# A change to a kernel

A Trainium2 kernel in Tile for eight cores. Each change is traced through the code before it is run; then its result is given, and at the end why.

## The inputs

From the reference program:

~~~python
D_MODEL = 1024
BATCH = 1
SEQ = 512
DEPTH = 1
LRU_WIDTH = 1024
LRU_HEADS = 16
LRU_HEAD_DIM = LRU_WIDTH // LRU_HEADS
LRU_CONV = 4
LRU_C = 8.0
HYENA_WIDTH = 1024
HYENA_ORDER = 2
HYENA_CONV = 3
FILTER_EMB = 33
FILTER_BANDS = (FILTER_EMB - 1) // 2
FILTER_HIDDEN = 64
DECAY_FAST = 0.3
DECAY_SLOW = 1.5
DECAY_TARGET = 1e-2
N_BRANCHES = 2
IN_COLS = 2 * LRU_WIDTH + (HYENA_ORDER + 1) * HYENA_WIDTH + N_BRANCHES * D_MODEL
N_EXPERTS = 16
CAPACITY_FACTOR = 2
D_FF_EXPERT = 2 * D_MODEL
EPS = 1e-6
kernel_name = "hybrid_rglru_hyena_ecmoe_encoder"
~~~

The reference program's inputs, by name, type and shape, before any split over the cores:

~~~text
x: bfloat16 [1, 512, 1024]
g_mix: bfloat16 [1, 1024]
w_in: bfloat16 [1, 1024, 7168]
conv_a_w: bfloat16 [1, 4, 1024]
conv_a_b: bfloat16 [1, 1024]
lru_w_r: bfloat16 [1, 2, 16, 64, 64]
lru_b_r: bfloat16 [1, 2, 1024]
lru_w_i: bfloat16 [1, 2, 16, 64, 64]
lru_b_i: bfloat16 [1, 2, 1024]
lru_lambda: bfloat16 [1, 2, 1024]
w_a_out: bfloat16 [1, 1024, 1024]
conv_b_w: bfloat16 [1, 3, 3072]
conv_b_b: bfloat16 [1, 3072]
filt_w1: bfloat16 [1, 33, 64]
filt_b1: bfloat16 [1, 64]
filt_w2: bfloat16 [1, 64, 64]
filt_b2: bfloat16 [1, 64]
filt_w3: bfloat16 [1, 64, 4096]
filt_freq: bfloat16 [1, 2, 64]
filt_bias: bfloat16 [1, 2, 1024]
w_b_out: bfloat16 [1, 1024, 1024]
w_o: bfloat16 [1, 1024, 1024]
g_ffn: bfloat16 [1, 1024]
w_router: bfloat16 [1, 1024, 16]
w_gate: bfloat16 [1, 16, 1024, 2048]
w_up: bfloat16 [1, 16, 1024, 2048]
w_down: bfloat16 [1, 16, 2048, 1024]
g_final: bfloat16 [1024]
~~~

## The kernel

This version passes the check below. Parts that the changes do not touch are left out, as marked.

~~~python
import math
import ml_dtypes
import numpy as np
import concourse.bass as bass
from concourse import mybir
ALL = ("core_a", "core_b", "hbm")
BF = mybir.dt.bfloat16
FH = mybir.dt.float16
F32 = mybir.dt.float32
ACT = mybir.ActivationFunctionType
ALU = mybir.AluOpType
AX = mybir.AxisListType
EPS = 1e-6
SQ = 8.0
CONTIG = "R (a b) f -> S (R a) b f"
GROUPS = [list(range(8))]
XS = 64.0
DEPTH = 3
def input_shard_spec():
    return {
        "conv_a_w": (None, None, ALL),
        "conv_a_b": (None, ALL),
# ... lines 23 to 28 left out
        "w_a_out": (None, None, ALL),
        "w_b_out": (None, None, ALL),
        "w_o": (None, None, ALL),
        "w_gate": (None, ALL, None, None),
        "w_up": (None, ALL, None, None),
        "w_down": (None, ALL, None, None),
    }
def _consts():
    n = np.arange(512)
    ph = 2.0 * np.pi * (((2 * n[:, None] + 1) * (2 * n[None, :] + 1)) % 4096) / 4096.0
    dft = np.cos(ph).reshape(4, 128, 512).transpose(1, 0, 2).reshape(128, 2048).astype(np.float16)
    ident = np.eye(128).astype(np.float16)
    identb = np.eye(128).astype(ml_dtypes.bfloat16)
    tri = (np.arange(128)[:, None] < np.arange(128)[None, :]).astype(np.float16)
    al = (np.pi * (2 * n + 1) / 2048.0).reshape(4, 128).T
    t = n.reshape(4, 128).T
    sgn = np.where(np.arange(128) % 2 == 0, 1.0, -1.0)[:, None]
    cf = np.concatenate(
        [np.cos(al) / 32.0, np.sin(al) / 32.0, -np.sin(al) / 32.0, -t / 511.0, sgn], 1
    ).astype(np.float32)
    cf2 = np.concatenate([np.eye(128), np.tile(np.arange(64)[None, :], (128, 1))], 1).astype(np.float32)
    tt = np.linspace(0.0, 1.0, 512)
    w = 2.0 * math.pi / 512 * n
    f = np.linspace(1e-4, 15, 16)
    z = np.concatenate([tt[:, None], np.cos(w[:, None] * f), -np.sin(w[:, None] * f)], 1)
    z = np.ascontiguousarray(np.concatenate([z, np.ones((512, 1))], 1).T).astype(np.float32)
    dl = np.abs(np.linspace(math.log(1e-2) / 1.5, math.log(1e-2) / 0.3, 1024)).astype(np.float32)
    eye = (np.eye(512) * XS).astype(np.float16)
    dcy = np.concatenate([-tt[:, None] * dl[None, :], -(tt + 1.0 / 511)[:, None] * dl[None, :]], 0)
    dcy = np.exp(dcy).reshape(2, 4, 128, 8, 128).transpose(3, 2, 0, 1, 4).reshape(1024, 1024).astype(np.float16)
    return dict(
        dec=dcy, dft=dft, ident=ident, identb=identb, tri=tri, cf=cf, cf2=cf2, z=z, eye=eye
    )
def kernel(tc, ins, outs):
    nc = tc.nc
    out = outs[0]
    cd = {k: nc.inline_tensor(a, name=f"cst_{k}") for k, a in _consts().items()}
    pid = nc.sync.partition_id()
    pidv = nc.vector.partition_id()
    with (
        tc.sbuf_pool(name="big", bufs=1) as bigp,
        tc.sbuf_pool(name="cst", bufs=1) as cp,
        tc.psum_pool(name="ps", bufs=8) as pp,
    ):
        def ps(shape=(128, 512), dt=F32):
            return pp.tile(list(shape), dt, name="ps")
        def big(kb, shape, dt, name):
            return bigp.tile(list(shape), dt, name=name, offset=int(kb * 1024))
        def sm(shape, dt, name):
            return cp.tile(list(shape), dt, name=name)
        S, A, P = nc.sync, nc.scalar, nc.gpsimd
        V, T = nc.vector, nc.tensor
        ET = mybir.EngineType
        with tc.manual_schedule(engines={ET.PE, ET.Activation, ET.DVE, ET.Pool, ET.SP}):
            x_sb = big(0, [128, 4, 1024], BF, "x_sb")
            xv = ins["x"][0].rearrange("(t p) d -> p t d", p=128)
            ident = sm([128, 128], FH, "ident")
            identb = sm([128, 128], BF, "identb")
            zt = big(30, [34, 512], F32, "zt")
            w1b = sm([34, 64], BF, "w1b")
            w2b = sm([65, 64], BF, "w2b")
            fqb = sm([65, 2, 64], BF, "fqb")
            prA = sm([16, 128], BF, "prA")
            prB = sm([32, 128], BF, "prB")
            cf = sm([128, 17], F32, "cf")
            pre = sm([128, 1], F32, "pre")
            zero = sm([128, 512], FH, "zero")
            tri = sm([128, 128], FH, "tri")
            iota = sm([128, 64], FH, "iota")
            cf2 = sm([128, 192], F32, "cf2")
            gfin = sm([64, 1024], BF, "gfin")
            nhalf = sm([128, 4], F32, "nhalf")
            V.memset(pre[:], 0.0)
            V.memset(zero[:], 0.0)
            V.memset(prA[:], 0.0)
            V.memset(prB[:], 0.0)
            w_in = big(16, [128, 7, 8, 128], BF, "w_in")
            wv = ins["w_in"][0].rearrange("(k p) (g c) -> p k g c", p=128, c=1024)
            def load_win(g):
                S.dma_start(out=w_in[:, g], in_=wv[:, :, g, bass.ds(pid * 128, 128)])
            own = lambda ap3: ap3[:, :, bass.ds(pid * 128, 128)]
            def warm(n):
                d = ps()
                for _ in range(n):
                    T.matmul(d[:], zero[:, 0:128], zero[:], start=True, stop=True)
            h1 = big(40, [65, 512], F32, "h1")
            h2 = big(42, [64, 513], FH, "h2")
            lwc = sm([128, 2, 2, 64], BF, "lwc")
            fb = sm([1, 256], BF, "fb")
            for t in range(4):
                S.dma_start(out=x_sb[:, t, :], in_=xv[:, t, :])
            A.dma_start(out=zt[:], in_=cd["z"][:, :])
            A.dma_start(out=w2b[0:64, :], in_=ins["filt_w2"][0])
            nc.scalar.activation(pre[:], pre[:], ACT.Sin)
            P.dma_start(out=fqb[:], in_=ins["filt_freq"][0:1].broadcast_to([65, 2, 64]))
            P.dma_start(out=w1b[0:33, :], in_=ins["filt_w1"][0])
            P.dma_start(out=w1b[33:34, :], in_=ins["filt_b1"][:, :])
            P.dma_start(out=w2b[64:65, :], in_=ins["filt_b2"][:, :])
            P.dma_start(out=ident[:], in_=cd["ident"][:, :])
            P.dma_start(out=prA[0:8, :], in_=ins["g_mix"][0].rearrange("(k p) -> k p", k=8))
            P.memset(nhalf[:], -0.5)
            P.memset(h1[64:65, :], 1.0)
            P.dma_start(out=prA[8:10, :], in_=ins["lru_lambda"][0])
            P.dma_start(out=cf[:], in_=cd["cf"][:, :])
            P.memset(h2[:, 512:513], 0.0)
            S.dma_start(
                out=prB[9:18, :],
                in_=ins["conv_b_w"][0].rearrange("k (g c) -> (k g) c", c=1024)[:, bass.ds(pid * 128, 128)],
            )
            S.dma_start(
                out=prB[18:21, :],
                in_=ins["conv_b_b"][0].rearrange("(g c) -> g c", g=3)[:, bass.ds(pid * 128, 128)],
            )
            load_win(2)
            S.dma_start(out=prB[0:4, :], in_=ins["conv_a_w"][0])
            S.dma_start(out=prB[4:5, :], in_=ins["conv_a_b"][:, :])
            S.dma_start(out=prB[5:7, :], in_=ins["lru_b_r"][0])
            S.dma_start(out=prB[7:9, :], in_=ins["lru_b_i"][0])
            load_win(0)
            w3b = sm([64, 4, 128], BF, "w3b")
            S.dma_start(out=w3b[:], in_=own(ins["filt_w3"][0].rearrange("h (q c) -> h q c", q=4)))
            dec = big(44, [128, 2, 4, 128], FH, "dec")
            S.dma_start(out=dec[:].rearrange("p d t c -> p (d t c)"), in_=cd["dec"][bass.ds(pid * 128, 128), :])
            dft = big(32, [128, 2, 4, 512], FH, "dft")
            S.dma_start(out=dft[:, 0].rearrange("p b c -> p (b c)"), in_=cd["dft"][:, :])
            for g in (3, 4, 1, 5, 6):
                load_win(g)
            wa = sm([128, 8, 128], BF, "wa")
            wb = sm([128, 8, 128], BF, "wb")
            wo = sm([128, 8, 128], BF, "wo")
            wr = sm([128, 16], BF, "wr")
            sel = sm([128, 4, 64], FH, "sel")
            for tl, nm in ((wb, "w_b_out"), (wa, "w_a_out"), (wo, "w_o")):
                S.dma_start(out=tl[:], in_=ins[nm][0].rearrange("(p k) c -> p k c", p=128))
            S.dma_start(out=wr[:], in_=ins["w_router"][0, bass.ds(pid * 128, 128), :])
            S.dma_start(
                out=sel[:], in_=cd["eye"][:, :].rearrange("(t p) c -> p t c", p=128)[:, :, bass.ds(pid * 64, 64)]
            )
            MAGIC = 12582912.0
            w1 = sm([34, 64], F32, "w1")
            w2 = sm([65, 64], F32, "w2")
            mu = [big(88, [64, 512], F32, "mu"), big(88, [64, 512], F32, "mu")]
            mv = [big(90, [64, 512], F32, "mv"), big(90, [64, 512], F32, "mv")]
            def reduce_arg(l, mps):
                V.tensor_scalar(mv[l][:], mps[:], MAGIC, MAGIC, op0=ALU.add, op1=ALU.subtract)
                V.tensor_tensor(mu[l][:], mps[:], mv[l][:], op=ALU.subtract)
            warm(9)
            V.scalar_tensor_tensor(w1[:], w1b[:], 1.0 / (2.0 * math.pi), fqb[0:34, 0], op0=ALU.mult, op1=ALU.mult)
            mp0 = ps((64, 512))
            T.matmul(mp0[:], w1[:], zt[:], start=True, stop=True)
            xnT = big(8, [128, 8, 512], FH, "xnT")
            ss = sm([128, 4], F32, "ss")
            rs = sm([128, 4], F32, "rs")
            xn = big(56, [128, 4, 1024], FH, "xn")
            jks = [big(64 + 2 * t, [128, 1024], BF, "jk") for t in range(4)]
            for t in range(3):
                nc.scalar.activation(jks[t][:], x_sb[:, t, :], ACT.Square, accum_out=ss[:, t : t + 1])
            pca = sm([128, 16], F32, "pca")
            warm(9)
            V.scalar_tensor_tensor(
                jks[3][:], x_sb[:, 3, :], 1.0, x_sb[:, 3, :], op0=ALU.mult, op1=ALU.mult, accum_out=ss[:, 3:4]
            )
            V.tensor_scalar(rs[:], ss[:], 1.0 / 1024, EPS, op0=ALU.mult, op1=ALU.add)
            P.tensor_tensor(rs[:], rs[:], nhalf[:], op=ALU.pow)
            for gi, nm in enumerate(("lru_w_r", "lru_w_i")):
                P.dma_start(out=lwc[:, gi], in_=ins[nm][0].rearrange("d h i j -> (h i) d j"))
            P.dma_start(out=fb[:], in_=ins["filt_bias"][0].rearrange("(a n) c -> a (n c)", a=1))
            V.tensor_copy(identb[:], ident[:])
            p_ps = ps((128, 16), BF)
            T.transpose(p_ps[:], prA[:], identb[0:16, 0:16])
            reduce_arg(0, mp0)
            V.scalar_tensor_tensor(w2[:], w2b[:], 1.0 / (2.0 * math.pi), fqb[:, 1], op0=ALU.mult, op1=ALU.mult)
            nc.scalar.activation(h1[0:64, :], mu[0][:], ACT.Sin, scale=6.283185)
            V.tensor_copy(pca[:], p_ps[:])
            tps = [ps((128, 2, 512), FH) for _ in range(4)]
            mp1 = ps((64, 512))
            for t in range(4):
                V.tensor_scalar(xn[:, t, :], x_sb[:, t, :], rs[:, t : t + 1], None, op0=ALU.mult)
                for k in range(8):
                    T.transpose(
                        tps[k // 2][:, k % 2, t * 128 : t * 128 + 128], xn[:, t, k * 128 : k * 128 + 128], ident[:]
                    )
                if t == 1:
                    T.matmul(mp1[:], w2[:], h1[:], start=True, stop=True)
            pc = sm([128, 32], F32, "pc")
            pb_ps = ps((128, 32), BF)
            T.transpose(pb_ps[:], prB[:], identb[0:32, 0:32])
            for k in range(8):
                if k in (2, 5, 7):
                    nc.scalar.activation(xnT[:, k, :], tps[k // 2][:, k % 2], ACT.Copy, scale=pca[:, k : k + 1])
                else:
                    V.tensor_scalar(xnT[:, k, :], tps[k // 2][:, k % 2], pca[:, k : k + 1], None, op0=ALU.mult)
                if k == 1:
# ... lines 222 to 245 left out
            def proj(g):
                p = ps()
                for k in range(8):
                    T.matmul(p[:], w_in[:, g, k, :], xnT[:, k, :], start=(k == 0), stop=(k == 7))
                return p
            def convb_mm(i):
                p = ps()
                for k in range(3):
                    T.matmul(p[:], dg[:, 4 + 3 * k + i, :], hyp[:, i, k : k + 512], start=(k == 0), stop=(k == 2))
                return p
            def convb_out(i, p, dst):
                if i == 0:
                    nc.scalar.activation(dst, p[:], ACT.Identity, bias=pc[:, 18:19])
                else:
                    nc.scalar.activation(dst, p[:], ACT.Identity, bias=cb16[:, i : i + 1], scale=1.0 / 16)
            w3v = w3b[:].rearrange("h (n d) c -> h d n c", n=2)
            pq = big(48, [128, 2, 4, 256], FH, "pq")
            def fmm(t):
                fps = ps()
                fv = fps[:].rearrange("p (d n c) -> p d n c", d=2, n=2)
                for d in range(2):
                    T.matmul(fv[:, d], h2[:, t * 128 + d : t * 128 + d + 128], w3v[:, d], start=True, stop=True)
                return fv
            def fdve(t, fv):
                hd = big(52 + 2 * (t % 2), [128, 2, 2, 128], FH, "hd")
                V.tensor_tensor(hd[:], fv, dec[:, :, t, None, :].broadcast_to([128, 2, 2, 128]), op=ALU.mult)
                hdf = hd[:].rearrange("p d n c -> p d (n c)")
                if t == 0:
                    V.tensor_tensor(hdf[0:1, 0], hdf[0:1, 0], fb[:], op=ALU.add)
                V.tensor_tensor(pq[:, 0, t, :], hdf[:, 0], hdf[:, 1], op=ALU.add)
                V.tensor_tensor(pq[:, 1, t, :], hdf[:, 1], hdf[:, 0], op=ALU.subtract)
            def s_half(t):
                V.tensor_scalar(dft[:, 1, t, :], dft[:, 0, t, ::-1], cf[:, 16:17], None, op0=ALU.mult)
# ... lines 279 to 312 left out
            def spec(f):
                kp = ps()
                for a in range(2):
                    for t in range(4):
                        T.matmul(
                            kp[:, a * 256 : a * 256 + 256],
                            dft[:, a, t, f * 128 : f * 128 + 128],
                            pq[:, a, t, :],
                            start=(t == 0),
                            stop=(t == 3),
                        )
                return kp
            def rot(f, kp):
                k1 = big(92 + 2 * (f % 2), [128, 512], F32, "k1")
                nc.scalar.activation(k1[:, 0:256], kp[:, 0:256], ACT.Copy, scale=cf[:, f : f + 1])
                nc.scalar.activation(k1[:, 256:512], kp[:, 0:256], ACT.Copy, scale=cf[:, 4 + f : 5 + f])
                V.scalar_tensor_tensor(
                    kre[:, f, :], kp[:, 256:512], cf[:, 8 + f : 9 + f], k1[:, 0:256], op0=ALU.mult, op1=ALU.add
                )
                V.scalar_tensor_tensor(
                    kim[:, f, :], kp[:, 256:512], cf[:, f : f + 1], k1[:, 256:512], op0=ALU.mult, op1=ALU.add
                )
            def tr_z(zc):
                tps = ps((128, 512), FH)
                for t in range(4):
                    T.transpose(tps[:, t * 128 : t * 128 + 128], zc[:, t * 128 : t * 128 + 128], ident[:])
                zT = big(85, [128, 512], FH, "zT")
                V.tensor_copy(zT[:], tps[:])
                return zT
            def fwd(hf, zT):
                up_ = ps()
                for a in range(2):
# ... lines 345 to 353 left out
                return up_
            def fwd_out(hf, up_):
                u16 = big(88 + hf, [128, 2, 2, 128], FH, "u16")
                nc.scalar.copy(u16[:].rearrange("p a f c -> p (a f c)"), up_[:])
                return u16
            def spec_mul(n, hf, u16):
                kr = kre[:, None, 2 * hf : 2 * hf + 2, n * 128 : n * 128 + 128].broadcast_to([128, 2, 2, 128])
                ki = kim[:, None, 2 * hf : 2 * hf + 2, n * 128 : n * 128 + 128].broadcast_to([128, 2, 2, 128])
                ta = big(52 + hf, [128, 2, 2, 128], FH, "ta")
                tb = big(54 + hf, [128, 2, 2, 128], FH, "tb")
                y2 = big(90 + hf, [128, 2, 2, 128], FH, "y2")
                V.tensor_tensor(ta[:], u16[:], kr, op=ALU.mult)
                V.tensor_tensor(tb[:], u16[:, ::-1], ki, op=ALU.mult)
                V.tensor_tensor(y2[:, 0], ta[:, 0], tb[:, 0], op=ALU.add)
                V.tensor_tensor(y2[:, 1], ta[:, 1], tb[:, 1], op=ALU.subtract)
                return y2
            def inv(yp, hf, y2):
                for a in range(2):
                    for f in range(2):
                        T.matmul(
                            yp[:],
                            y2[:, a, f, :],
                            dft[:, a, 2 * hf + f, :],
                            start=(hf == 0 and a == 0 and f == 0),
                            stop=(hf == 1 and a == 1 and f == 1),
                        )
# ... lines 380 to 384 left out
            def gate_mm(d, gi):
                gp = ps()
                T.matmul(gp[:], lw[:, d, gi, :], xa[:], start=True, stop=True)
                return gp
            def gate_out(gp, d, gi):
                nc.scalar.activation(
                    (aa, ti)[gi][:, d, :], gp[:], ACT.Tanh, scale=0.5, bias=hb[:, 2 * gi + d : 2 * gi + d + 1]
                )
# ... lines 393 to 420 left out
            for d in range(2):
                nc.scalar.activation(
                    om[:, d, :], aa[:, d, :], ACT.Exp, scale=hs2[:, d : d + 1], bias=hs2[:, d : d + 1]
                )
            V.tensor_scalar(ti[:], ti[:], 1.0, None, op0=ALU.add)
            z1 = big(81, [128, 512], FH, "z1")
            V.tensor_tensor(z1[:], yp[:], gx[:, 0, :], op=ALU.mult)
            pp4 = proj(4)
            zT = tr_z(z1)
            V.tensor_tensor(ti[:], ti[:], xa[:, None, :].broadcast_to([128, 2, 512]), op=ALU.mult)
            for d in range(2):
                nc.scalar.activation(
                    aa[:, d, :], aa[:, d, :], ACT.Exp, scale=hs[:, d : d + 1], bias=hs[:, d : d + 1]
                )
            V.tensor_scalar(om[:], om[:], 1.0, None, op0=ALU.min)
            u0 = fwd(0, zT)
            u1 = fwd(1, zT)
            nc.scalar.copy(hyp[:, 2, 1:513], pp4[:])
            nc.scalar.activation(om16[:], om[:], ACT.Sqrt, scale=-0.25 / 256, bias=quart[:])
            V.memset(om16[:, 0, 0:1], 0.5 / 16)
            V.memset(om16[:, 1, 511:512], 0.5 / 16)
# ... lines 442 to 445 left out
            V.tensor_tensor(ti[:], ti[:], om16[:], op=ALU.mult)
            V.tensor_tensor_scan(hsc[:, 0, :], aa[:, 0, :], ti[:, 0, :], 0.0, op0=ALU.mult, op1=ALU.add)
            y2a = spec_mul(1, 0, u16a)
            y2b = spec_mul(1, 1, u16b)
            convb_out(2, p, gx[:, 1, :])
            nc.scalar.activation(gel[:], pp1[:], ACT.Gelu_apprx_tanh)
            V.tensor_tensor_scan(
                hsc[:, 1, ::-1], aa[:, 1, ::-1], ti[:, 1, ::-1], 0.0, op0=ALU.mult, op1=ALU.add
            )
            pp5 = proj(5)
# ... lines 456 to 458 left out
            ua = big(83, [128, 512], FH, "ua")
            V.tensor_tensor(ua[:], hsc[:, 0, :], hsc[:, 1, :], op=ALU.add)
            V.tensor_tensor(ua[:], ua[:], gel[:], op=ALU.mult)
            ub = big(82, [128, 512], FH, "ub")
            ub_done = V.scalar_tensor_tensor(
                ub[:], yp[:], 1.0 / XS, gx[:, 1, :], op0=ALU.mult, op1=ALU.mult
            )
            nc.scalar.activation(gab[:, 0, :], pp5[:], ACT.Tanh, scale=0.5)
            pp6 = proj(6)
            nc.scalar.activation(gab[:, 1, :], pp6[:], ACT.Tanh, scale=0.5)
            V.tensor_scalar(gab[:], gab[:], 0.5, 0.5, op0=ALU.mult, op1=ALU.add)
            xo = sm([128, 4, 128], FH, "xo")
            xoT = sm([128, 512], FH, "xoT")
            V.tensor_scalar(xo[:], x_sb[:, :, bass.ds(pidv * 128, 128)], 1.0 / XS, None, op0=ALU.mult)
            tps = ps((128, 512), FH)
            for t in range(4):
                T.transpose(tps[:, t * 128 : t * 128 + 128], xo[:, t, :], ident[:])
            nc.scalar.copy(xoT[:], tps[:])
            P.dma_start(out=tri[:], in_=cd["tri"][:, :])
            P.dma_start(out=cf2[:], in_=cd["cf2"][:, :])
            P.dma_start(out=gfin[:], in_=ins["g_final"][None, :].broadcast_to([64, 1024]))
            V.tensor_copy(iota[:], cf2[:, 128:192])
            prC = sm([8, 128], BF, "prC")
            P.dma_start(out=prC[:], in_=ins["g_ffn"][0].rearrange("(k p) -> k p", k=8))
            pg = sm([128, 8], F32, "pg")
            p_ps = ps((128, 8), BF)
            T.transpose(p_ps[:], prC[:], identb[0:8, 0:8])
            V.tensor_copy(pg[:], p_ps[:])
            wrf = sm([128, 16], F32, "wrf")
            V.tensor_scalar(wrf[:], wr[:], pg[:, bass.ds(pidv, 1)], None, op0=ALU.mult)
        def allgather_at(cc, sem, dst, src, pat="R p f -> S p R f"):
            sizes = {"b": 8} if "b" in pat else None
            return cc.remote_dma_broadcast_einops(dst, src, remote_sem=sem, repeat=pat, sizes=sizes)
        def allgather(dst, src, pat="R p f -> S p R f"):
            with tc.collective(replica_groups=GROUPS, shared_outs=[dst], sems=1) as cc:
                inc = allgather_at(cc, cc.sems[0], dst, src, pat)
                cc.wait_inc(cc.sems[0], inc, acquire=[dst])
        uaall = big(19 * 8, [128, 8, 512], FH, "uaall")
        uball = big(20 * 8, [128, 8, 512], FH, "uball")
        keys = []
        for e in range(2):
            for j in range(4):
                keys += [("g", e, j), ("u", e, j)]
        for q in range(2):
            keys += [("d", 0, 0, q), ("d", 1, 0, q)]
        for pc_ in (1, 2):
            keys += [("d", 0, pc_), ("d", 1, pc_)]
        blocks = list(range(12, 19)) + [5, 4, 6, 7, 8, 2, 0, 19, 20, 1] + [12, 13, 14, 15, 5, 4, 6]
        chunks = {}
        inflight = []
        def dep(d, on, why):
            tc.add_manual_dep(
                d.ins,
                on.ins.name,
                mybir.DependencyInfo(mybir.DependencyClass.Sync, mybir.DependencyReason.DATA),
                reason=why,
            )
        def load_h(n, after=None):
            for _ in range(n):
                i, hf = divmod(len(inflight), 2)
                key = keys[i]
                e = key[1]
                wide = key[0] == "d" and key[2] > 0
                if hf == 0:
                    chunks[key] = big(8 * blocks[i], [128, 16, 256] if wide else [128, 8, 512], BF, "wch")
                w = chunks[key]
                if wide:
                    col = 256 + 256 * key[2]
                    src = ins["w_down"][0, e].rearrange("(j p) d -> p j d", p=128)[:, :, col : col + 256]
                elif key[0] == "d":
                    q = key[3]
                    src = ins["w_down"][0, e].rearrange("(j p) d -> p j d", p=128)[:, 8 * q : 8 * q + 8, 0:512]
                else:
                    nm = "w_gate" if key[0] == "g" else "w_up"
                    src = ins[nm][0, e].rearrange("(k p) f -> p k f", p=128)[:, :, key[2] * 512 : key[2] * 512 + 512]
                m = 8 if wide else 4
                d = S.dma_start(out=w[:, m * hf : m * hf + m], in_=src[:, m * hf : m * hf + m])
                if after is not None:
                    dep(d, after, "keep the queues free for an exchange")
                if len(inflight) >= DEPTH:
                    dep(d, inflight[-DEPTH], "bound the weights in flight")
                inflight.append(d)
        load_h(15)
        with tc.collective(replica_groups=GROUPS, shared_outs=[uaall[:], uball[:]], sems=2) as cc:
            inc_a = allgather_at(cc, cc.sems[0], uaall[:], ua[:], CONTIG)
            inc_b = allgather_at(cc, cc.sems[1], uball[:], ub[:], CONTIG)
            cc.wait_inc(cc.sems[0], inc_a, acquire=[uaall[:]])
            cc.wait_inc(cc.sems[1], inc_b, acquire=[uball[:]])
        load_h(4, ub_done)
        mg = big(87, [128, 512], FH, "mg")
        def mix(w, g):
            yps = ps()
            for k in range(8):
                T.matmul(yps[:], w[:, k, :], g[:, k, :], start=(k == 0), stop=(k == 7))
            return yps
        def warm_on(src, n):
            d = ps()
            for _ in range(n):
                T.matmul(d[:], src[:, 0:128], src[:], start=True, stop=True)
        m1 = big(88, [128, 512], F32, "t1")
        m2 = big(90, [128, 512], F32, "t2")
        ya = mix(wa, uaall)
        V.scalar_tensor_tensor(m1[:], ya[:], 16.0 / XS, gab[:, 0, :], op0=ALU.mult, op1=ALU.mult)
        warm_on(ub, 1)
        yb = mix(wb, uball)
        V.tensor_tensor(m2[:], yb[:], gab[:, 1, :], op=ALU.mult)
        mg_done = V.tensor_tensor(mg[:], m1[:], m2[:], op=ALU.add)
        mgall = big(8, [128, 8, 512], FH, "mgall")
        allgather(mgall[:], mg[:], CONTIG)
        load_h(4, mg_done)
        warm_on(mg, 12)
# ... lines 570 to 574 left out
        x1s = big(84, [128, 512], FH, "x1s")
        with tc.manual_schedule(engines={ET.PE}):
            xT = ps()
            for k in range(8):
                T.matmul(xT[:], wo[:, k, :], mgall[:, k, :], start=(k == 0), stop=False)
            T.matmul(xT[:], ident[:], xoT[:], start=False, stop=True)
            V.tensor_copy(x1T[:], xT[:])
            nc.scalar.activation(sqT[:], xT[:], ACT.Square, scale=SQ)
            xs = ps()
            lp = ps((128, 68))
            for t in range(4):
                o = xs[:, t * 128 : t * 128 + 128]
                for k in range(8):
                    T.matmul(o, mgall[:, k, t * 128 : t * 128 + 128], wo[:, k, :], start=(k == 0), stop=False)
                T.matmul(o, ident[:], xo[:, t, :], start=False, stop=True)
                if t == 0:
                    for q in range(4):
# ... lines 592 to 602 left out
        x1all = big(24, [128, 8, 512], FH, "x1all")
        with tc.collective(replica_groups=GROUPS, shared_outs=[lgall[:], x1all[:]], sems=2) as cc:
            inc_a = allgather_at(cc, cc.sems[0], lgall[:], lg[:])
            inc_b = allgather_at(cc, cc.sems[1], x1all[:], x1s[:])
            cc.wait_inc(cc.sems[0], inc_a, acquire=[lgall[:]])
            cc.wait_inc(cc.sems[1], inc_b, acquire=[x1all[:]])
        load_h(11, lg_done)
        warm_on(x1s, 6)
        L = sm([128, 4, 17], F32, "L")
# ... lines 612 to 644 left out
        for e in range(2):
            for j in range(4):
# ... lines 647 to 655 left out
                )
            V.tensor_tensor(eq[:, e], eq[:, e], tri[:, None, :].broadcast_to([128, 4, 128]), op=ALU.add)
            V.tensor_scalar(eq[:, e], eq[:, e], 0.0, None, op0=ALU.is_gt)
        for e in range(2):
            for t in range(4):
                o = cps[:, t * 2 + e : t * 2 + e + 1]
                others = [j for j in range(4) if j != t]
                for j in others:
                    T.matmul(
                        o, gt[:, e, j, t * 128 : t * 128 + 128], onesh[:], start=(j == others[0]), stop=False
                    )
                T.matmul(o, eq[:, e, t, :], onesh[:], start=False, stop=True)
            if e == 0:
                warm_on(x1s, 7)
# ... lines 670 to 679 left out
        xe = big(76, [128, 8, 128], FH, "xe")
        for hf in range(2):
            g = ps()
            for r4 in range(4):
                r = hf * 4 + r4
                for t in range(4):
                    nc.tensor.matmul(
                        g[:, r4 * 128 : r4 * 128 + 128],
                        x1all[:, r, t * 128 : t * 128 + 128],
                        oh[:, t, :],
                        start=(t == 0),
                        stop=(t == 3),
                    )
            nc.vector.tensor_tensor(
                xe[:, hf * 4 : hf * 4 + 4, :],
                g[:].rearrange("p (r c) -> p r c", r=4),
                pg[:, 4 * hf : 4 * hf + 4, None].broadcast_to([128, 4, 128]),
                op=ALU.mult,
            )
        for t in range(4):
            for e in range(2):
                V.tensor_scalar(
                    ohv[:, t, e, :], iota[:], cnt[:, t, e : e + 1], af[:, t, e : e + 1],
                    op0=ALU.is_equal, op1=ALU.mult,
                )
        tps = ps((128, 512), FH)
        for t in range(4):
            T.transpose(tps[:, t * 128 : t * 128 + 128], ohv[:, t].rearrange("p e c -> p (e c)"), ident[:])
        pT = sm([128, 512], FH, "pT")
        nc.scalar.copy(pT[:], tps[:])
        pall = sm([128, 8, 64], FH, "pall")
        with tc.collective(replica_groups=GROUPS, shared_outs=[pall[:]], sems=1) as cc:
            inc = cc.remote_dma_broadcast_einops(
                pall[:], pT[:], remote_sem=cc.sems[0], rearrange="R p (S f) -> S p R f", sizes={"f": 64}
            )
            cc.wait_inc(cc.sems[0], inc, acquire=[pall[:]])
        load_h(14)
        hT = big(72, [128, 2, 16, 64], BF, "hT")
        for e in range(2):
            for j in range(4):
                gps, ups = ps((128, 256)), ps((128, 256))
                for kind, pt in (("g", gps), ("u", ups)):
                    w = chunks[(kind, e, j)]
                    for f in range(4):
                        for k in range(8):
                            nc.tensor.matmul(
                                pt[:, f * 64 : f * 64 + 64],
                                w[:, k, f * 128 : f * 128 + 128],
                                xe[:, k, e * 64 : e * 64 + 64],
                                start=(k == 0),
                                stop=(k == 7),
                            )
                sg = big(92 + j % 2, [128, 256], F32, "sg")
                nc.scalar.activation(sg[:], gps[:], ACT.Silu)
                nc.vector.tensor_tensor(
                    hT[:, e, 4 * j : 4 * j + 4, :].rearrange("p f c -> p (f c)"), sg[:], ups[:], op=ALU.mult
                )
        ye = big(78, [128, 1024], BF, "ye")
        pieces = [(0, 512), (512, 256), (768, 256)]
        yeall = [big(16 * 8 + c0 / 64, [128, 8, cw], BF, "yeall%d" % c0) for c0, cw in pieces]
        fo = []
        for c0, cw in pieces:
            f = ps((64, cw))
            for t in range(4):
                T.matmul(
                    f[:], sel[:, t, :], x1all[:, c0 // 128 : (c0 + cw) // 128, t * 128 : t * 128 + 128],
                    start=(t == 0), stop=False,
                )
            fo.append(f)
        fs = sm([64, 3], F32, "fs")
        fr = sm([64, 1], F32, "fr")
        fg = big(72, [64, 512], F32, "fg")
        yo = sm([64, 1024], BF, "yo")
        dm = ps()
        def filler(n):
            for _ in range(n):
                T.matmul(dm[:], zero[:, 0:128], zero[:], start=True, stop=True)
        def combine(i):
            c0, cw = pieces[i]
            for r in range(8):
                T.matmul(fo[i][:], pall[:, r, :], yeall[i][:, r, :], start=False, stop=(r == 7))
            jk = big(80 + i, [64, cw], BF, "jk3")
            nc.scalar.activation(jk[:], fo[i][:], ACT.Square, accum_out=fs[:, i : i + 1])
        with tc.manual_schedule(engines={ET.PE}):
            for i, (c0, cw) in enumerate(pieces):
                yps = ps((128, cw))
                if i == 0:
                    for q in range(2):
                        for jj in range(8):
                            for e in range(2):
                                T.matmul(
                                    yps[e * 64 : e * 64 + 64, :],
                                    hT[:, e, 8 * q + jj, :],
                                    chunks[("d", e, 0, q)][:, jj, :],
                                    start=(q == 0 and jj == 0),
                                    stop=(q == 1 and jj == 7),
                                )
                else:
                    for jj in range(16):
                        for e in range(2):
                            T.matmul(
                                yps[e * 64 : e * 64 + 64, :],
                                hT[:, e, jj, :],
                                chunks[("d", e, i)][:, jj, :],
                                start=(jj == 0),
                                stop=(jj == 15),
                            )
                    filler(1)
                if cw == 512:
                    V.tensor_copy(ye[:, c0 : c0 + cw], yps[:])
                else:
                    nc.scalar.copy(ye[:, c0 : c0 + cw], yps[:])
            with tc.collective(replica_groups=GROUPS, shared_outs=[y[:] for y in yeall], sems=3) as cc:
                incs = [
                    allgather_at(cc, cc.sems[i], yeall[i][:], ye[:, c0 : c0 + cw]) for i, (c0, cw) in enumerate(pieces)
                ]
                for i in range(3):
                    cc.wait_inc(cc.sems[i], incs[i], acquire=[yeall[i][:]])
            combine(0)
            combine(1)
            filler(3)
            combine(2)
        V.tensor_tensor(fg[:], fo[0][:], gfin[:, 0:512], op=ALU.mult)
        V.scalar_tensor_tensor(fr[:], fs[:, 0:1], EPS * 1024, fs[:, 1:2], op0=ALU.add, op1=ALU.add)
        V.tensor_scalar(fr[:], fr[:], fs[:, 2:3], 1.0 / 1024, op0=ALU.add, op1=ALU.mult)
        P.tensor_tensor(fr[:], fr[:], nhalf[0:64, 0:1], op=ALU.pow)
        nc.scalar.activation(yo[:, 0:512], fg[:], ACT.Copy, scale=fr[:, 0:1])
        for i in (1, 2):
            c0, cw = pieces[i]
            V.scalar_tensor_tensor(
                yo[:, c0 : c0 + cw], fo[i][:], fr[:, 0:1], gfin[:, c0 : c0 + cw], op0=ALU.mult, op1=ALU.mult
            )
        yoall = big(18 * 8, [64, 8, 1024], BF, "yoall")
        allgather(yoall[:], yo[:])
        S.dma_start(out=out[0].rearrange("(r p) d -> p r d", p=64), in_=yoall[:])
~~~

## The check

Each version is built for the chip and then run in the instruction-level simulator with its race detector on. The run must end, and the outputs must be finite and agree with the reference within bounds. A version can fail by a data race, a semaphore race, a deadlock, NaN or inf, wrong values, a read of memory that it has not written, or a refusal by the build. The simulator fills memory that was never written with NaN and refuses most reads of bytes that still belong to an earlier tile. Tile gives a tile its slot at its first write; tiles of one tag take their slots in the order in which the code first writes them, while other ready work may be reordered; a deadlock over slots is found when the kernel is built. The race detector takes semaphore waits and drains, with what follows from them, as order. Queue order serves between TensorE's matmuls and transposes, except in the row-tile case below; on another engine it does not order a compute instruction's write after an earlier compute instruction's read, whatever the distance. It also counts as data races, when nothing orders them, two engines on one PSUM bank and 32-partition quadrant, reads included; two matmuls from different row tiles of one tiling mode into one bank and quadrant; and two Pool instructions in which different Q7 cores both read or both write the same 16 partitions, the cores being counted from each operand's start partition. A wait on an engine's compute instruction covers its earlier compute instructions. Most reads of SBUF or PSUM bytes last written under another tensor's name are refused, padding included.

## Change 1, to the kernel above

~~~diff
--- before.py
+++ after.py
@@ -38,6 +38,7 @@
     ph = 2.0 * np.pi * (((2 * n[:, None] + 1) * (2 * n[None, :] + 1)) % 4096) / 4096.0
     dft = np.cos(ph).reshape(4, 128, 512).transpose(1, 0, 2).reshape(128, 2048).astype(np.float16)
     ident = np.eye(128).astype(np.float16)
+    identx = (np.eye(128) * XS).astype(np.float16)
     identb = np.eye(128).astype(ml_dtypes.bfloat16)
     tri = (np.arange(128)[:, None] < np.arange(128)[None, :]).astype(np.float16)
     al = (np.pi * (2 * n + 1) / 2048.0).reshape(4, 128).T
@@ -53,11 +54,10 @@
     z = np.concatenate([tt[:, None], np.cos(w[:, None] * f), -np.sin(w[:, None] * f)], 1)
     z = np.ascontiguousarray(np.concatenate([z, np.ones((512, 1))], 1).T).astype(np.float32)
     dl = np.abs(np.linspace(math.log(1e-2) / 1.5, math.log(1e-2) / 0.3, 1024)).astype(np.float32)
-    eye = (np.eye(512) * XS).astype(np.float16)
     dcy = np.concatenate([-tt[:, None] * dl[None, :], -(tt + 1.0 / 511)[:, None] * dl[None, :]], 0)
     dcy = np.exp(dcy).reshape(2, 4, 128, 8, 128).transpose(3, 2, 0, 1, 4).reshape(1024, 1024).astype(np.float16)
     return dict(
-        dec=dcy, dft=dft, ident=ident, identb=identb, tri=tri, cf=cf, cf2=cf2, z=z, eye=eye
+        dec=dcy, dft=dft, ident=ident, identb=identb, tri=tri, cf=cf, cf2=cf2, z=z, identx=identx
     )
 def kernel(tc, ins, outs):
     nc = tc.nc
@@ -94,9 +94,10 @@
             pre = sm([128, 1], F32, "pre")
             zero = sm([128, 512], FH, "zero")
             tri = sm([128, 128], FH, "tri")
+            identx = sm([128, 128], FH, "identx")
             iota = sm([128, 64], FH, "iota")
             cf2 = sm([128, 192], F32, "cf2")
-            gfin = sm([64, 1024], BF, "gfin")
+            gfin = sm([128, 2, 64], BF, "gfin")
             nhalf = sm([128, 4], F32, "nhalf")
             V.memset(pre[:], 0.0)
             V.memset(zero[:], 0.0)
@@ -157,12 +158,14 @@
             wb = sm([128, 8, 128], BF, "wb")
             wo = sm([128, 8, 128], BF, "wo")
             wr = sm([128, 16], BF, "wr")
-            sel = sm([128, 4, 64], FH, "sel")
             for tl, nm in ((wb, "w_b_out"), (wa, "w_a_out"), (wo, "w_o")):
                 S.dma_start(out=tl[:], in_=ins[nm][0].rearrange("(p k) c -> p k c", p=128))
             S.dma_start(out=wr[:], in_=ins["w_router"][0, bass.ds(pid * 128, 128), :])
             S.dma_start(
-                out=sel[:], in_=cd["eye"][:, :].rearrange("(t p) c -> p t c", p=128)[:, :, bass.ds(pid * 64, 64)]
+                out=gfin[:],
+                in_=ins["g_final"].rearrange("(h d) -> h d", h=2)[None, :, bass.ds(pid * 64, 64)].broadcast_to(
+                    [128, 2, 64]
+                ),
             )
             MAGIC = 12582912.0
             w1 = sm([34, 64], F32, "w1")
@@ -475,8 +478,8 @@
                 T.transpose(tps[:, t * 128 : t * 128 + 128], xo[:, t, :], ident[:])
             nc.scalar.copy(xoT[:], tps[:])
             P.dma_start(out=tri[:], in_=cd["tri"][:, :])
+            P.dma_start(out=identx[:], in_=cd["identx"][:, :])
             P.dma_start(out=cf2[:], in_=cd["cf2"][:, :])
-            P.dma_start(out=gfin[:], in_=ins["g_final"][None, :].broadcast_to([64, 1024]))
             V.tensor_copy(iota[:], cf2[:, 128:192])
             prC = sm([8, 128], BF, "prC")
             P.dma_start(out=prC[:], in_=ins["g_ffn"][0].rearrange("(k p) -> k p", k=8))
@@ -499,10 +502,9 @@
         for e in range(2):
             for j in range(4):
                 keys += [("g", e, j), ("u", e, j)]
-        for q in range(2):
-            keys += [("d", 0, 0, q), ("d", 1, 0, q)]
-        for pc_ in (1, 2):
-            keys += [("d", 0, pc_), ("d", 1, pc_)]
+        for h in range(2):
+            for q in range(2):
+                keys += [("d", 0, h, q), ("d", 1, h, q)]
         blocks = list(range(12, 19)) + [5, 4, 6, 7, 8, 2, 0, 19, 20, 1] + [12, 13, 14, 15, 5, 4, 6]
         chunks = {}
         inflight = []
@@ -518,21 +520,17 @@
                 i, hf = divmod(len(inflight), 2)
                 key = keys[i]
                 e = key[1]
-                wide = key[0] == "d" and key[2] > 0
                 if hf == 0:
-                    chunks[key] = big(8 * blocks[i], [128, 16, 256] if wide else [128, 8, 512], BF, "wch")
+                    chunks[key] = big(8 * blocks[i], [128, 8, 512], BF, "wch")
                 w = chunks[key]
-                if wide:
-                    col = 256 + 256 * key[2]
-                    src = ins["w_down"][0, e].rearrange("(j p) d -> p j d", p=128)[:, :, col : col + 256]
-                elif key[0] == "d":
-                    q = key[3]
-                    src = ins["w_down"][0, e].rearrange("(j p) d -> p j d", p=128)[:, 8 * q : 8 * q + 8, 0:512]
+                if key[0] == "d":
+                    h, q = key[2:]
+                    src = ins["w_down"][0, e].rearrange("(j p) d -> p j d", p=128)
+                    src = src[:, 8 * q : 8 * q + 8, 512 * h : 512 * h + 512]
                 else:
                     nm = "w_gate" if key[0] == "g" else "w_up"
                     src = ins[nm][0, e].rearrange("(k p) f -> p k f", p=128)[:, :, key[2] * 512 : key[2] * 512 + 512]
-                m = 8 if wide else 4
-                d = S.dma_start(out=w[:, m * hf : m * hf + m], in_=src[:, m * hf : m * hf + m])
+                d = S.dma_start(out=w[:, 4 * hf : 4 * hf + 4], in_=src[:, 4 * hf : 4 * hf + 4])
                 if after is not None:
                     dep(d, after, "keep the queues free for an exchange")
                 if len(inflight) >= DEPTH:
@@ -707,12 +705,14 @@
             T.transpose(tps[:, t * 128 : t * 128 + 128], ohv[:, t].rearrange("p e c -> p (e c)"), ident[:])
         pT = sm([128, 512], FH, "pT")
         nc.scalar.copy(pT[:], tps[:])
-        pall = sm([128, 8, 64], FH, "pall")
-        with tc.collective(replica_groups=GROUPS, shared_outs=[pall[:]], sems=1) as cc:
-            inc = cc.remote_dma_broadcast_einops(
-                pall[:], pT[:], remote_sem=cc.sems[0], rearrange="R p (S f) -> S p R f", sizes={"f": 64}
-            )
-            cc.wait_inc(cc.sems[0], inc, acquire=[pall[:]])
+        xr = sm([128, 2, 4, 64], FH, "xr")
+        xb = x1all[:].rearrange("p r (t b c) -> p r b t c", t=4, b=2)
+        for h in range(2):
+            V.tensor_copy(
+                xr[:, h], xb[:, bass.ds(4 * h + ((pidv & 6) >> 1), 1), bass.ds(pidv & 1, 1)].rearrange("p r b t c -> p (r b t) c")
+            )
+        pall = big(24, [128, 8, 512], FH, "pall")
+        allgather(pall[:], pT[:])
         load_h(14)
         hT = big(72, [128, 2, 16, 64], BF, "hT")
         for e in range(2):
@@ -735,80 +735,87 @@
                     hT[:, e, 4 * j : 4 * j + 4, :].rearrange("p f c -> p (f c)"), sg[:], ups[:], op=ALU.mult
                 )
         ye = big(78, [128, 1024], BF, "ye")
-        pieces = [(0, 512), (512, 256), (768, 256)]
-        yeall = [big(16 * 8 + c0 / 64, [128, 8, cw], BF, "yeall%d" % c0) for c0, cw in pieces]
+        yeall = sm([128, 2, 8, 64], BF, "yeall")
+        yo = sm([128, 264], F32, "yo")
+        yoh = yo[:, 0:256].bitcast(FH)
+        st = yo[:, 256:264].rearrange("p (h t) -> p h t", h=2)
+        yoall = big(56, [128, 8, 264], F32, "yoall")
+        yout = big(80, [128, 4, 1024], BF, "yout")
         fo = []
-        for c0, cw in pieces:
-            f = ps((64, cw))
-            for t in range(4):
-                T.matmul(
-                    f[:], sel[:, t, :], x1all[:, c0 // 128 : (c0 + cw) // 128, t * 128 : t * 128 + 128],
-                    start=(t == 0), stop=False,
-                )
+        for h in range(2):
+            f = ps((128, 256))
+            T.matmul(f[:], identx[:], xr[:, h].rearrange("p t c -> p (t c)"), start=True, stop=False)
             fo.append(f)
-        fs = sm([64, 3], F32, "fs")
-        fr = sm([64, 1], F32, "fr")
-        fg = big(72, [64, 512], F32, "fg")
-        yo = sm([64, 1024], BF, "yo")
         dm = ps()
         def filler(n):
             for _ in range(n):
                 T.matmul(dm[:], zero[:, 0:128], zero[:], start=True, stop=True)
-        def combine(i):
-            c0, cw = pieces[i]
-            for r in range(8):
-                T.matmul(fo[i][:], pall[:, r, :], yeall[i][:, r, :], start=False, stop=(r == 7))
-            jk = big(80 + i, [64, cw], BF, "jk3")
-            nc.scalar.activation(jk[:], fo[i][:], ACT.Square, accum_out=fs[:, i : i + 1])
+        def down(h):
+            yps = ps()
+            for q in range(2):
+                for jj in range(8):
+                    for e in range(2):
+                        T.matmul(
+                            yps[e * 64 : e * 64 + 64, :],
+                            hT[:, e, 8 * q + jj, :],
+                            chunks[("d", e, h, q)][:, jj, :],
+                            start=(q == 0 and jj == 0),
+                            stop=(q == 1 and jj == 7),
+                        )
+            V.tensor_copy(ye[:, 512 * h : 512 * h + 256], yps[:, 0:256])
+            nc.scalar.copy(ye[:, 512 * h + 256 : 512 * h + 512], yps[:, 256:512])
+        def combine(h):
+            f = fo[h]
+            for t in range(4):
+                for r in range(8):
+                    T.matmul(
+                        f[:, t * 64 : t * 64 + 64], pall[:, r, t * 128 : t * 128 + 128], yeall[:, h, r, :],
+                        start=False, stop=(t == 3 and r == 7),
+                    )
+            sq = big(88 + h, [128, 256], FH, "sq")
+            nc.scalar.activation(sq[:], f[:], ACT.Square, scale=1.0 / XS)
+            V.scalar_tensor_tensor(
+                yoh[:, 256 * h : 256 * h + 256].rearrange("p (t c) -> p t c", t=4),
+                f[:].rearrange("p (t c) -> p t c", t=4),
+                1.0 / XS,
+                gfin[:, h, None, :].broadcast_to([128, 4, 64]),
+                op0=ALU.mult,
+                op1=ALU.mult,
+            )
+            V.tensor_reduce(st[:, h], sq[:].rearrange("p (t c) -> p t c", t=4), axis=AX.X, op=ALU.add)
         with tc.manual_schedule(engines={ET.PE}):
-            for i, (c0, cw) in enumerate(pieces):
-                yps = ps((128, cw))
-                if i == 0:
-                    for q in range(2):
-                        for jj in range(8):
-                            for e in range(2):
-                                T.matmul(
-                                    yps[e * 64 : e * 64 + 64, :],
-                                    hT[:, e, 8 * q + jj, :],
-                                    chunks[("d", e, 0, q)][:, jj, :],
-                                    start=(q == 0 and jj == 0),
-                                    stop=(q == 1 and jj == 7),
-                                )
-                else:
-                    for jj in range(16):
-                        for e in range(2):
-                            T.matmul(
-                                yps[e * 64 : e * 64 + 64, :],
-                                hT[:, e, jj, :],
-                                chunks[("d", e, i)][:, jj, :],
-                                start=(jj == 0),
-                                stop=(jj == 15),
-                            )
-                    filler(1)
-                if cw == 512:
-                    V.tensor_copy(ye[:, c0 : c0 + cw], yps[:])
-                else:
-                    nc.scalar.copy(ye[:, c0 : c0 + cw], yps[:])
-            with tc.collective(replica_groups=GROUPS, shared_outs=[y[:] for y in yeall], sems=3) as cc:
+            down(0)
+            down(1)
+            with tc.collective(replica_groups=GROUPS, shared_outs=[yeall[:]], sems=2) as cc:
                 incs = [
-                    allgather_at(cc, cc.sems[i], yeall[i][:], ye[:, c0 : c0 + cw]) for i, (c0, cw) in enumerate(pieces)
+                    cc.remote_dma_broadcast_einops(
+                        yeall[:, h], ye[:, 512 * h : 512 * h + 512], remote_sem=cc.sems[h],
+                        rearrange="R p (S f) -> S p R f", sizes={"f": 64},
+                    )
+                    for h in range(2)
                 ]
-                for i in range(3):
-                    cc.wait_inc(cc.sems[i], incs[i], acquire=[yeall[i][:]])
+                for h in range(2):
+                    cc.wait_inc(cc.sems[h], incs[h], acquire=[yeall[:, h]])
+            filler(2)
             combine(0)
+            filler(4)
             combine(1)
-            filler(3)
-            combine(2)
-        V.tensor_tensor(fg[:], fo[0][:], gfin[:, 0:512], op=ALU.mult)
-        V.scalar_tensor_tensor(fr[:], fs[:, 0:1], EPS * 1024, fs[:, 1:2], op0=ALU.add, op1=ALU.add)
-        V.tensor_scalar(fr[:], fr[:], fs[:, 2:3], 1.0 / 1024, op0=ALU.add, op1=ALU.mult)
-        P.tensor_tensor(fr[:], fr[:], nhalf[0:64, 0:1], op=ALU.pow)
-        nc.scalar.activation(yo[:, 0:512], fg[:], ACT.Copy, scale=fr[:, 0:1])
-        for i in (1, 2):
-            c0, cw = pieces[i]
-            V.scalar_tensor_tensor(
-                yo[:, c0 : c0 + cw], fo[i][:], fr[:, 0:1], gfin[:, c0 : c0 + cw], op0=ALU.mult, op1=ALU.mult
-            )
-        yoall = big(18 * 8, [64, 8, 1024], BF, "yoall")
         allgather(yoall[:], yo[:])
-        S.dma_start(out=out[0].rearrange("(r p) d -> p r d", p=64), in_=yoall[:])
+        fr = sm([128, 4], F32, "fr")
+        V.tensor_reduce(
+            fr[:],
+            yoall[:, :, 256:264].rearrange("p r (h t) -> p t r h", h=2),
+            axis=AX.XY,
+            op=ALU.add,
+        )
+        V.tensor_scalar(fr[:], fr[:], 1.0 / 1024, EPS / (XS * XS), op0=ALU.mult, op1=ALU.add)
+        P.tensor_tensor(fr[:], fr[:], nhalf[:], op=ALU.pow)
+        for t in range(4):
+            V.tensor_scalar(
+                yout[:, t].rearrange("p (h r c) -> p r h c", h=2, r=8),
+                yoall[:, :, 0:256].bitcast(FH).rearrange("p r (h t c) -> p r h t c", h=2, t=4)[:, :, :, t],
+                fr[:, t : t + 1],
+                None,
+                op0=ALU.mult,
+            )
+            (S, A)[t % 2].dma_start(out=out[0].rearrange("(t p) d -> p t d", p=128)[:, t], in_=yout[:, t])
~~~

### Trace

1. The hunks in order.
 - `_consts`: `eye` (512x512) goes and `identx` (64 on a 128x128 diagonal, fp16) comes.
 - Tiles: `identx` [128,128] is added, `gfin` becomes [128,2,64], and `sel` goes. `gfin` is loaded on `S` with a `pid` slice, and `identx` on `P`.
 - Keys and `load_h`: eight `d` keys (e, h, q), all [128,8,512].
 - `xr` [128,2,4,64] is copied from `x1all`. `pall` becomes [128,8,512] at 24 KiB and is filled by a full allgather.
 - Tail: `yeall` moves to the small pool. `yo` is F32 [128,264], `yoall` sits at 56 KiB and `yout` at 80 KiB. There are two `fo` banks, new `down` and `combine`, a collective with two semaphores, a final reduction and four output DMAs.

2. Key and load counts. There are 16 g/u keys and 2*2*2 = 8 `d` keys, so 24. `blocks` has 7+10+7 = 24. `load_h` calls sum to 15+4+4+11+14 = 48 halves, exactly 24 keys. Index 16 is (d,0,0,0) in block 1. Index 17 is (d,1,0,0) in block 12. Index 23 is (d,1,1,1) in block 6. `down` reads `chunks[("d", e, h, q)][:, jj, :]` with jj 0..7, inside 8 rows. The source rows `8*q..8*q+8` and columns `512*h..` fit [2048,1024]. Every key read has been created.

3. Does `xr` hold the right columns? The old `xe` matmul uses `x1all[:, r, t*128..]` with tokens on partitions, so `x1all[p,r,128t+c]` is token 128t+p, column 128r+c. The new owner of columns 512h+64·pid+c needs r = 4h+pid//2 and half pid&1. `bass.ds(4 * h + ((pidv & 6) >> 1), 1)` gives that: pid 0 gives r=0, b=0; pid 5, h=1 gives r=6, b=1; pid 7, h=1 gives r=7, b=1. The largest index is 7 of 8. The result is [128,4,64], matching `xr[:, h]`. The register offset is on `V`, where `pidv` lives, and `x_sb[:, :, bass.ds(pidv * 128, 128)]` already slices that way. The `&` and `>>` on it are builder arithmetic that the printed lines do not settle.

4. `pall` lies on `x1all`. Both are 8*512*2 = 8192 bytes at 24 KiB. Is `x1all` read afterwards? The printed readers are the `xe` matmuls and the `xr` copies, both written earlier in the code. The old `sel` matmuls, which would have read it later, are deleted. No weight load uses block 3, because `blocks` contains no 3. A peer could write early, before this core has finished its reads. The destination is in `shared_outs`, and `mgall` over `xnT` at 8 KiB relies on the same release before peers are told ready. Locally, Tile makes the new tile wait for the release of the old one. Nothing is left that reads the old name.

5. Other offsets. `yoall`: 8*264*4 = 8448 bytes, 57344..65792. It touches blocks 7 and 8, which hold key 10 (g,1,1) and key 11 (u,1,1), last read in the gate loop. `hT` starts at 72 KiB, `xe` at 76, `ye` at 78..80. `yout` is 4*1024*2 = 8 KiB, 80..88. `sq` is 512 bytes at 88 and at 89. The second-round `d` blocks are 1, 12..15, 5, 4, 6, that is 8..16, 96..128, 32..56 KiB. None meets 24..32, 56..64.25 or 80..90. Earlier tiles there (`ub`, `x1s`, `mg`) have had their last reader by then.

6. Small pool, bytes per partition. Added: `identx` 256, `xr` 1024, `yeall` 2048. Removed or shrunk: `sel` 512, `gfin` 1792, old `pall` 1024, `yo` 992, and `fs` 12, which the growth of `fr` by 12 offsets. The net change is about -990, so space shrinks.

7. PSUM accumulation. `f` is [128,256] F32, 1 KiB, one bank. `T.matmul(f[:], identx[:], ..., start=True, stop=False)` clears the bank's bits and sets columns 0..255 in all four quadrants. Every later matmul in `combine` has `start=False` and writes columns `t*64..t*64+64`, all bits set, so it adds. No second `start=True` touches that bank; `filler` writes `dm`. Do columns of t=0..2, never given `stop`, matter? The Trainium skill's PSUM page states that `last_mm` behaves as flag 0, so on the chip the late `stop` changes nothing.

8. Bank sharing. Does `down` make DVE and ACT read one `yps` bank at once? `V.tensor_copy(... yps[:, 0:256])` and `nc.scalar.copy(... yps[:, 256:512])` do share it, as do the Square and the `scalar_tensor_tensor` on `f`. Tile's bank tracker orders same-bank accesses of two engines within one tensor, and manual scheduling there covers PE order only. They serialize. In `yps`, e=0 writes partitions 0..63 and e=1 64..127: column tiles with K=128, disjoint quadrants, each with its own first `start`.

9. Slots of tag `ps`. After the gates the first writes run `fo[0]`, `fo[1]`, `yps` twice, `dm`: five live banks of eight, one fewer pair than before. `fo` needs only `xr` and `identx`. `dm` is first written after both `down` calls, in code order. No slot cycle appears.

10. The exchange of `ye`. `rearrange="R p (S f) -> S p R f"` with f=64 sends core S the columns 512h+64S..+64 of every R, landing in `yeall[:, h]` [128,8,64]; the deleted `pall` exchange used the same shapes. Each half has its own semaphore and its own wait with `acquire=[yeall[:, h]]`; together they cover `yeall[:]`, and `combine(h)` reads only its half. The contraction `pall[:, r, t*128..]` against `yeall[:, h, r, :]` runs over 128 rows (e c) of core r, giving tokens 128t+p. That agrees with the identity term's layout.

11. Scale. The identity term is 64·(x1/64), so `f` is at true scale. `sq` = (f/64)², summed to F32 `st`. Then `1.0/1024` and `EPS/(XS*XS)` give mean(f²)/4096 + EPS/4096, and pow -0.5 gives 64/rms. `yoh` = f/64·g, and the product is f·g/rms. For f near 1, `sq` is about 2.4e-4, within normal fp16; smaller ones lose only about 3e-8 each, harmless in the sum. Overflow needs f near 16000.

12. The packed `yo`. `yoh` covers 512 fp16 in F32 columns 0..255, and `st` covers 256..263; `combine(0)` and `combine(1)` write columns 0..255 and 256..511 and both rows of `st`. All 264 words are written before `allgather(yoall[:], yo[:])`. Could fp16 pairs read as F32 be NaN? An F32 exponent of all ones needs the upper fp16 exponent all ones, which a finite value lacks.

13. Unpacking. `p r (h t) -> p t r h` is [128,4,8,2], reduced XY into [128,4], summing all eight owners and both halves. `yout[:, t]` as `p r h c` is [128,8,2,64]; the input with `[:, :, :, t]` has the same shape. Column h·512+r·64+c matches step 10. `fr` and `nhalf` are both [128,4]. Output rows 128t+p cover 512 tokens, bf16 to bf16 over HWDGE, with no cast.

14. Operands. `scalar_tensor_tensor` has one PSUM input. The Pool `pow` and the reduction use SBUF. The `gfin` load broadcasts a [1,2,64] slice on `S` using the SP `pid`, and the old code read all 1024 of `g_final`. `identx` is loaded on `P` long before its one reader.

15. Weighing. No fault follows from the printed lines. The riskiest access is peers writing `pall` over `x1all`; it is closed by the `xr` copies and `xe` matmuls being the last readers and by `shared_outs=[dst]`. The residual doubt is builder handling of the register expression and the bitcast slices. The forecast is a pass.

Verdict before the run: it passes the check (chance of passing: 83 in 100).

### Result

The version passed the check.

## Why change 1 passed

A near version produced NaN or inf:

~~~text
concourse.bass_interp.WorkerFailure: Worker process crashed during simulation: 2 (exit code 1), 4 (exit code 1), 5 (exit code 1), 7 (exit code 1)
Worker 2 raised bass_rust.NonfiniteError: yo_1644 has 27 nan elements, 0.039950284090909095%
(The other workers' errors are in this exception's `raised`, and on stderr.)
~~~

From that version to this one:

~~~diff
--- before.py
+++ after.py
@@ -737,7 +737,8 @@
         ye = big(78, [128, 1024], BF, "ye")
         yeall = sm([128, 2, 8, 64], BF, "yeall")
-        yo = sm([128, 528], FH, "yo")
-        st = yo[:, 512:528].bitcast(F32).rearrange("p (h t) -> p h t", h=2)
-        yoall = big(56, [128, 8, 528], FH, "yoall")
+        yo = sm([128, 264], F32, "yo")
+        yoh = yo[:, 0:256].bitcast(FH)
+        st = yo[:, 256:264].rearrange("p (h t) -> p h t", h=2)
+        yoall = big(56, [128, 8, 264], F32, "yoall")
         yout = big(80, [128, 4, 1024], BF, "yout")
         fo = []
@@ -775,5 +776,5 @@
             nc.scalar.activation(sq[:], f[:], ACT.Square, scale=1.0 / XS)
             V.scalar_tensor_tensor(
-                yo[:, 256 * h : 256 * h + 256].rearrange("p (t c) -> p t c", t=4),
+                yoh[:, 256 * h : 256 * h + 256].rearrange("p (t c) -> p t c", t=4),
                 f[:].rearrange("p (t c) -> p t c", t=4),
                 1.0 / XS,
@@ -804,5 +805,5 @@
         V.tensor_reduce(
             fr[:],
-            yoall[:, :, 512:528].bitcast(F32).rearrange("p r (h t) -> p t r h", h=2),
+            yoall[:, :, 256:264].rearrange("p r (h t) -> p t r h", h=2),
             axis=AX.XY,
             op=ALU.add,
@@ -813,5 +814,5 @@
             V.tensor_scalar(
                 yout[:, t].rearrange("p (h r c) -> p r h c", h=2, r=8),
-                yoall[:, :, 0:512].rearrange("p r (h t c) -> p r h t c", h=2, t=4)[:, :, :, t],
+                yoall[:, :, 0:256].bitcast(FH).rearrange("p r (h t c) -> p r h t c", h=2, t=4)[:, :, :, t],
                 fr[:, t : t + 1],
                 None,
~~~

The easiest place to break is the packed exchange buffer: `yo` carries fp16 results and fp32 sums of squares in one tile. The dtype under which the tile is sent decides how a finiteness check reads its bytes.

Here `yo = sm([128, 264], F32, "yo")` is sent as fp32. Columns 256 to 263 are true fp32 sums. Columns 0 to 255 are fp16 pairs: the eight exponent bits of each word are the upper fp16's five exponent bits and three mantissa bits, so a word is non-finite only if that fp16 already is.

The near version declared `yo = sm([128, 528], FH, "yo")` and put the sums in by `bitcast(F32)`. The low half of an fp32 sum is arbitrary mantissa bits, and as fp16 about one pattern in 32 has an all-ones exponent. The message fits: 27 of 128*528 = 67584 elements is 0.03995%. There are 128*8 = 1024 low halves, so about 32 hits are expected. The read that raised is likely the exchange's, `allgather(yoall[:], yo[:])`; the message does not name the instruction. The rule, that elements are tested in the dtype of the view through which they are read, comes from the simulator's source; `yo[:]` takes no bitcast, so here that is the tile's declared dtype. A plain copy would move the same bytes on a chip either way (not run).

The trace in hindsight. The forecast was right. Step 12 decided it: it asked whether fp16 pairs read as F32 could be NaN and answered from the upper half's exponent bits, which is the property the near version lacked in the other direction. Step 15 nevertheless ranked `pall` over `x1all` as the riskiest access. Recounted: 48 half loads, 24 keys, `yoall` at 57344 to 65792, five PSUM banks, and a small-pool change of 3328 - 4320 = -992 bytes before padding, with `fs` (-12) and `fr` (+12) cancelling. The pass settles the doubts left open in steps 3 and 15: the builder accepts the `pidv` expression with `&` and `>>`, and the bitcast slices. Step 4 leaned partly on the `mgall` precedent; the run agrees with it.

To carry over. When a change packs two dtypes into one tile to send it in one exchange, check how every element reads in the dtype of the view that the exchange reads it through, which is the tile's declared dtype only where there is no bitcast: finite fp16 pairs stay finite as fp32, but the low half of an fp32 value can read as an fp16 NaN or inf.
